# A change to a kernel

A Trainium2 kernel in raw Bass. Each change is traced through the code before it is run; then its result is given, and at the end why.

## The inputs

From the reference program:

~~~python
D_MODEL = 1024
BATCH = 1
SEQ = 1024
DEPTH = 1
D_MIX = D_MODEL
D_SSM = D_MIX // 2
SSM_GROUP = 16
N_SSM_GROUPS = D_SSM // SSM_GROUP
SSM_STATE = 64
D_ATTN = D_MIX - D_SSM
N_HEADS = 8
QK_NOPE_DIM = 64
QK_ROPE_DIM = 32
QK_HEAD_DIM = QK_NOPE_DIM + QK_ROPE_DIM
V_HEAD_DIM = D_ATTN // N_HEADS
Q_LORA_RANK = 256
KV_LORA_RANK = 128
ROPE_THETA = 10000.0
Q_BLOCK = 128
D_IN_PROJ = D_SSM + Q_LORA_RANK + KV_LORA_RANK + QK_ROPE_DIM
PEER_HEADS = 8
PEER_N_KEYS = 128
PEER_N_EXPERTS = PEER_N_KEYS * PEER_N_KEYS
PEER_TOPK = 16
PEER_QUERY_DIM = 256
PEER_HALF = PEER_QUERY_DIM // 2
TOKEN_CHUNK = 128
N_ADA = 6
EPS = 1e-6
kernel_name = 'hybrid_s5_mla_peer_block'
~~~

The reference program's inputs, by name, type and shape:

~~~text
x: float32 [1, 1024, 1024]
c: float32 [1, 1024]
positions: int32 [1, 1024]
w_ada: float32 [1, 1024, 6144]
b_ada: float32 [1, 6144]
norm_mix: float32 [1, 1024]
norm_ffn: float32 [1, 1024]
w_in: float32 [1, 1024, 928]
lam_re: float32 [1, 32, 64]
lam_im: float32 [1, 32, 64]
log_dt: float32 [1, 32]
b_re: float32 [1, 32, 64, 16]
b_im: float32 [1, 32, 64, 16]
c_re: float32 [1, 32, 16, 64]
c_im: float32 [1, 32, 16, 64]
d_skip: float32 [1, 32, 16]
w_glu: float32 [1, 512, 512]
b_glu: float32 [1, 512]
q_a_norm: float32 [1, 256]
w_uq: float32 [1, 256, 768]
kv_a_norm: float32 [1, 128]
w_ukv: float32 [1, 128, 1024]
q_norm: float32 [1, 96]
k_norm: float32 [1, 96]
out_norm_ssm: float32 [1, 512]
out_norm_attn: float32 [1, 512]
w_out: float32 [1, 1024, 1024]
w_query: float32 [1, 1024, 2048]
sub_keys: float32 [1, 2, 128, 128]
expert_down: float32 [1, 16384, 1024]
expert_up: float32 [1, 16384, 1024]
~~~

## The kernel

This version passes the check below. Parts that the changes do not touch are left out, as marked.

~~~python
import math
from contextlib import ExitStack
import numpy as np
import concourse.bass as bass
from concourse import mybir
FP32 = mybir.dt.float32
U32 = mybir.dt.uint32
I32 = mybir.dt.int32
ALU = mybir.AluOpType
ACT = mybir.ActivationFunctionType
AX = mybir.AxisListType
P = 128
D = 1024
KD = D // P
SEQ = 1024
NT = SEQ // P
# ... lines 17 to 28 left out
PH, PK, TOPK = 8, 128, 16
# ... lines 30 to 39 left out
SHIFT_M, SCALE_M, GATE_M, SHIFT_F, SCALE_F, GATE_F = 0, 8, 16, 24, 32, 40
class Chain:
    def __init__(self, eng, sem, base=0):
        self.eng, self.sem, self.base, self.n = eng, sem, base, 0
# ... lines 44 to 57 left out
def place(nc, name, shape, kb, dt=FP32):
    return nc.alloc_sbuf_tensor_at(name, shape, dt, offset=BIG + int(kb * KB))
def banks(ctx, nc, name, n):
    return [ctx.enter_context(nc.psum_tensor(f"{name}{i}", [P, 512], FP32)) for i in range(n)]
def bcast(ap, axis, shape):
    return ap.unsqueeze(axis).to_broadcast(shape)
# ... lines 64 to 72 left out
def phase_ab(nc, A, S):
    ctx = ExitStack()
    S.ident = nc.alloc_sbuf_tensor("ident", [P, P], FP32)
    S.cols = nc.alloc_sbuf_tensor("cols", [P, V_END + 3 * T2], FP32)
    S.vec = S.cols[:, 0:V_END]
    S.mod = nc.alloc_sbuf_tensor("mod", [P, 48], FP32)
    S.a_m = nc.alloc_sbuf_tensor("a_m", [P, KD], FP32)
    S.a_f = nc.alloc_sbuf_tensor("a_f", [P, KD], FP32)
    S.rope = nc.alloc_sbuf_tensor("rope", [P, 2, NT, HALF], FP32)
    S.gqk = nc.alloc_sbuf_tensor("gqk", [P, 2, DQK], FP32)
    S.gcol = nc.alloc_sbuf_tensor("gcol", [DQK, 2], FP32)
    S.eps = nc.alloc_sbuf_tensor("eps", [P, 1], FP32)
    S.ssa = nc.alloc_sbuf_tensor("ssa", [P, NT], FP32)
    S.pr_t = place(nc, "pr_t", [P, T2, P], 0)
    S.pi_t = place(nc, "pi_t", [P, T2, P], 8)
    S.toep = place(nc, "toep", [P, G, P], 16)
    S.rr = place(nc, "rr", [P, T2, L + 1, C], 32)
    S.ri = place(nc, "ri", [P, T2, L + 1, C], 41)
    S.wr = place(nc, "wr", [P, T2, NC], 50)
    S.wi = place(nc, "wi", [P, T2, NC], 58)
    S.r8 = place(nc, "r8", [P, T2, NC], 66)
# ... lines 94 to 100 left out
    S.ug = place(nc, "ug", [P, G, NC], 74)
    S.ct = place(nc, "ct_lat", [P, 3, SEQ], 90)
    S.kr = place(nc, "kr", [P, NT, DR], 102)
# ... lines 104 to 112 left out
    small = lambda *a: ctx.enter_context(nc.sbuf_tensor(*a))
# ... lines 114 to 126 left out
    st = small("stat_b", [P, NT, 4], FP32)
# ... lines 128 to 132 left out
    with ctx:
# ... lines 134 to 136 left out
        sem = lambda n: ctx.enter_context(nc.semaphore(n))
# ... lines 138 to 144 left out
        sq_ready, sq_used, std_ready, rstd_ready, row_done, xn_ready, mod_ready = (sem(f"a_{n}") for n in ("sq", "squsd", "std", "rstd", "row", "xn", "mod"))
# ... lines 146 to 174 left out
        def _(pool):
# ... lines 176 to 193 left out
            for i in range(NT):
                pool.wait_ge(cstd_ready, 2 * i + 2)
                own.step(nc.gpsimd.tensor_scalar(st[:, i, 0:2], st[:, i, 0:2], EPS, None, ALU.add))
                nc.gpsimd.tensor_tensor(st[:, i, 2:4], st[:, i, 0:2], neghalf[:], ALU.pow).then_inc(crec_ready, 1)
        @block.scalar
        def _(act):
# ... lines 200 to 212 left out
            s.activation(trig[:, 3, :], trig[:, 1, :], ACT.Sin, bias=halfpi[:], scale=-1.0).then_inc(trig_ready, 1)
# ... lines 214 to 219 left out
            act.wait_ge(sq_used, KD)
            s.activation(rx[:, 0, :], k0[:, 0:NT], ACT.Sqrt, scale=1.0 / D, bias=S.eps[:]).then_inc(std_ready, 1)
            act.wait_ge(mod_ready, 1)
            act.wait_ge(xn_ready, KD)
# ... lines 224 to 233 left out
            for i in range(NT):
                act.wait_ge(mla_done, i + 1)
                bank = (m0, m1)[i % 2]
                s.activation(junk[:, 0:QL], bank[:, 0:QL], ACT.Square, scale=QL ** -0.5, accum_out=st[:, i, 0:1]).then_inc(cstd_ready, 1)
                s.activation(junk[:, QL:], bank[:, QL:QL + KL], ACT.Square, scale=KL ** -0.5, accum_out=st[:, i, 1:2]).then_inc(cstd_ready, 1)
# ... lines 239 to 244 left out
                s.activation(S.kr[:, i, :], bank[:, QL + KL:QL + KL + DR], ACT.Copy).then_inc(c_scaled, 1)
                s.activation(cl[:, 0:QL], bank[:, 0:QL], ACT.Copy, scale=st[:, i, 2:3]).then_inc(c_scaled, 1)
                s.activation(cl[:, QL:QL + KL], bank[:, QL:QL + KL], ACT.Copy, scale=st[:, i, 3:4]).then_inc(c_scaled, 1)
            ct_evict(NT - 1)
            def k_evict(n):
                act.wait_ge(k_done, n + 1)
                s.activation(ksb[:, 4 * n:4 * n + 4, :], (k0, t0, t1, k0)[n][0:32, :].rearrange("p (t n) -> p t n", t=4), ACT.Copy).then_inc(k_out, 1)
            def u_evict(j):
                act.wait_ge(u_done, j + 1)
                s.activation(up[:, :, j, :], (u0, u1)[j % 2].rearrange("p (g c) -> p g c", c=C), ACT.Copy).then_inc(u_out, 1)
            def p_evict(m):
                act.wait_ge(p_t, m + 1)
                s.activation((S.pr_t, S.pi_t)[m // 4][:, 4 * (m % 4):4 * (m % 4) + 4, :], (t0, t1)[m % 2][:].rearrange("p (t n) -> p t n", n=P),
                             ACT.Copy).then_inc(p_out, 1)
# ... lines 259 to 265 left out
            for q in range(0, G // 4, 2):
                act.wait_ge(g_done, q + 1)
                s.activation(S.ug[:, 4 * q:4 * q + 4, :], (m0, m1, cb, k0)[q % 4][:].rearrange("p (g n) -> p g n", g=4), ACT.Copy).then_inc(g_out_a, 1)
        @block.tensor
        def _(pe):
            t = nc.tensor
            pe.wait_ge(zeroed, 3)
            for k in range(KD):
                pe.wait_ge(sq_ready, k + 1)
                for i in range(NT):
                    last = t.matmul(k0[:, i:i + 1], sqx[:, k % 2, tile(i)], ones[:, 0:1], start=k == 0 and i == 0, stop=k == KD - 1,
                                    skip_group_check=True)
# ... lines 278 to 343 left out
        def _(dve):
# ... lines 345 to 386 left out
            v.scalar_tensor_tensor(S.a_m[:], S.mod[:, SCALE_M:SCALE_M + KD], 1.0, S.vec[:, V_NM:V_NM + KD], ALU.add, ALU.mult).then_inc(mod_ready, 1)
            dve.wait_ge(mod_ready, 1)
            dve.wait_ge(xn_ready, KD)
# ... lines 390 to 438 left out
            v.tensor_tensor(eye16[:], S.ident[0:32, 0:C], S.ident[0:32, C:2 * C], ALU.add).then_inc(k_ready, 1)
# ... lines 440 to 449 left out
            v.tensor_tensor(ksb[:, :, 0:C], ksb[:, :, 0:C], tc[0][0:32], ALU.add).then_inc(k_sb, 1)
# ... lines 451 to 456 left out
            tt = [tmp[:, k, 0:T2] for k in range(4)]
# ... lines 458 to 485 left out
def phase_c(nc, A, S):
    TQ = 4
    W = TQ * NC
    S.yst = place(nc, "yst", [P, NT, KS, P], 183)
    S.ss = nc.alloc_sbuf_tensor("ss_s5", [P, NT], FP32)
# ... lines 491 to 501 left out
    with ExitStack() as ctx:
        ones = ctx.enter_context(nc.sbuf_tensor("ones_c", [P, 1], FP32))
        r0, r1, i0, i1, y0, y1, t0, t1 = banks(ctx, nc, "pcc", 8)
        sem = lambda n: ctx.enter_context(nc.semaphore(n))
# ... lines 506 to 516 left out
        def _(pe):
            t = nc.tensor
            def states(q):
                if q >= 2:
                    pe.wait_ge(s_read, q - 1)
                for coef, bank in ((S.pr_t, (r0, r1)[q % 2]), (S.pi_t, (i0, i1)[q % 2])):
                    for n in range(TQ):
                        tt = q * TQ + n
# ... lines 525 to 528 left out
            def outputs(q):
# ... lines 530 to 532 left out
                for half in range(2):
                    for n in range(4):
                        g = 2 * TQ * q + 4 * half + n
                        tt, a, nl = g // 2, g % 2, (g // 2) % TQ
                        o = (y0, y1)[half][:, n * NC:(n + 1) * NC]
                        t.matmul(o, S.toep[:, g, :], S.ug[:, g, :], start=True, stop=False)
                        t.matmul(o, S.rr[:, tt, 1:L + 1, :].rearrange("p k c -> p (k c)"),
                                 xs[:, q % 2, 0, a, nl * NC:(nl + 1) * NC], start=False, stop=False)
                        last = t.matmul(o, S.ri[:, tt, 1:L + 1, :].rearrange("p k c -> p (k c)"),
                                        xs[:, q % 2, 1, a, nl * NC:(nl + 1) * NC], start=False, stop=True)
                    last.then_inc(y_done, 1)
            def square_sums(b):
# ... lines 545 to 547 left out
                for n in range(4):
                    i = 4 * (b % 2) + n
                    last = t.matmul(t0[:, i:i + 1], squares[:, b % 2, n * P:(n + 1) * P], ones[:], start=b == 0 and n == 0,
                                    stop=b >= 6, skip_group_check=True)
# ... lines 552 to 559 left out
            for b in range(8):
                if b >= 2:
                    pe.wait_ge((tr_out_a, tr_out_d)[b % 2], b // 2)
                for n in range(4):
                    last = t.transpose((t0, t1)[b % 2][:, n * P:(n + 1) * P], S.ug[:, 4 * b + n, :], S.ident[:])
# ... lines 565 to 567 left out
            for b in range(8):
                if b >= 2:
                    pe.wait_ge((t2_out_a, t2_out_d)[b % 2], b // 2)
                for n in range(4):
                    last = t.transpose((t0, t1)[b % 2][:, n * P:(n + 1) * P],
                                       yp[:, 4 * (b % 2) + n, (b // 2) * P:(b // 2 + 1) * P], S.ident[:])
# ... lines 574 to 588 left out
        def _(dve):
            v = nc.vector
            own = S.chain(dve, "dve")
            for q in range(4):
# ... lines 593 to 600 left out
                own.mark(v.tensor_tensor(sp_[:, q % 2, 0], tv[:, 0], tv[:, 1], ALU.add))
# ... lines 602 to 606 left out
                for n in range(2):
                    v.tensor_tensor_scan(z[:, q % 2, n], quarter(S.r8, q), sp_[:, q % 2, n], 0.0, ALU.mult, ALU.add).then_inc(z_ready, 1)
# ... lines 609 to 628 left out
        def _(pool):
# ... lines 630 to 633 left out
            for q in range(4):
# ... lines 635 to 647 left out
                for a in range(2):
                    p.tensor_tensor(x3(0, a), t3(0, a), t3(1, a), ALU.subtract).then_inc(x_ready, 1)
                    p.tensor_tensor(x3(1, a), t3(2, a), t3(3, a), ALU.add).then_inc(x_ready, 1)
        @block.scalar
        def _(act):
            s = nc.scalar
            def square_and_scale(b):
# ... lines 655 to 660 left out
                s.activation(ys, ys, ACT.Copy, scale=S.vec[:, V_OS + k:V_OS + k + 1])
# ... lines 662 to 665 left out
            for b in range(0, 8, 2):
                act.wait_ge(tr_done, b + 1)
                s.activation(yp[:, :, 4 * b * C:4 * (b + 1) * C].rearrange("p i (g c) -> p i g c", c=C),
                             t0[:].rearrange("p (g i c) -> p i g c", g=4, c=C), ACT.Copy).then_inc(tr_out_a, 1)
            for b in range(0, 8, 2):
                act.wait_ge(t2_done, b + 1)
                s.activation(yt[:, b // 2, :].rearrange("p (c i) -> p i c", i=L)[:, 0:4, :],
                             t0[:].rearrange("p (i c) -> p i c", i=4), ACT.Copy).then_inc(t2_out_a, 1)
# ... lines 674 to 682 left out
def phase_d(nc, A, S):
    S.qt = place(nc, "qt", [DQK, NT, H, P], 0)
    S.kt = place(nc, "kt", [DQK, H, SEQ], 32)
    S.v = place(nc, "v", [P, NT, DS], 64)
# ... lines 687 to 697 left out
    with ExitStack() as ctx:
# ... lines 699 to 701 left out
        sem = lambda n: ctx.enter_context(nc.semaphore(n))
# ... lines 703 to 712 left out
        def _(pe):
            t = nc.tensor
            pe.wait_ge(w_in, 32)
            for it in range(NT + 1):
# ... lines 717 to 732 left out
                if 0 <= i:
# ... lines 734 to 736 left out
                    for h in range(H):
                        last = t.transpose((tq0, tq1)[h // 4][0:DQK, (h % 4) * P:(h % 4 + 1) * P], qs[:, i % 2, h, :], S.ident[:])
# ... lines 739 to 743 left out
                    for h in range(H):
                        last = t.transpose((tk0, tk1)[h // 4][0:DQK, (h % 4) * P:(h % 4 + 1) * P], kf[:, i % 2, h, :], S.ident[:])
                    last.then_inc(tk_done, 1)
        @block.scalar
        def _(act):
            s = nc.scalar
            for it in range(NT + 1):
                i = it
                if i < NT:
# ... lines 753 to 760 left out
                    for n, bank in enumerate((k0, k1)):
# ... lines 762 to 765 left out
                    s.activation(ss[:, i, 0:H], ss[:, i, 0:H], ACT.Sqrt, scale=1.0 / DQK, bias=S.eps[:]).then_inc(std, 1)
                    for n, bank in enumerate((k0, k1)):
                        kv = bank[:].rearrange("p (h n) -> p h n", h=4)
                        last = s.activation(S.v[:, i, n * 256:(n + 1) * 256].rearrange("p (h n) -> p h n", h=4), kv[:, :, DN:], ACT.Copy)
                    last.then_inc(squared, 1)
                i = it - 1
                if 0 <= i:
                    act.wait_ge(tq_done, i + 1)
                    for n, bank in enumerate((tq0, tq1)):
                        s.activation(S.qt[:, i, 4 * n:4 * n + 4, :], bank[0:DQK, :].rearrange("p (h n) -> p h n", h=4),
                                     ACT.Copy, scale=S.gcol[:, 0:1]).then_inc(q_out, 1)
                i = it
                if i < NT:
                    act.wait_ge(summed, 2 * i + 2)
                    s.activation(ss[:, i, H:], ss[:, i, H:], ACT.Sqrt, scale=1.0 / DQK, bias=S.eps[:]).then_inc(std, 1)
        @block.vector
        def _(dve):
            v = nc.vector
            own = S.chain(dve, "dve")
            for n in range(2):
                g1 = bcast(S.gqk[:, n, DN:DN + HALF], 1, [P, NT, HALF])
                g2 = bcast(S.gqk[:, n, DN + HALF:], 1, [P, NT, HALF])
                for m, (g, fn) in enumerate(((g1, 1), (g2, 0), (g2, 1), (g1, 0))):
# ... lines 789 to 791 left out
            own.mark(v.tensor_reduce(kss[:], ksq[:], AX.X, ALU.add))
            x1, x2 = S.kr[:, :, 0:HALF], S.kr[:, :, HALF:]
            for m, x in enumerate((x1, x2, x2, x1)):
# ... lines 795 to 797 left out
            own.mark(v.tensor_tensor(krr[:, :, HALF:], rk[:, 2], rk[:, 3], ALU.add))
            own.wait()
            v.tensor_copy(rk[:, 0], tab[:, 0, 0]).then_inc(tab_ready, 1)
            for it in range(NT + 1):
                i = it
                if i < NT:
                    dve.wait_ge(squared, 2 * i + 1)
                    v.tensor_reduce(ss[:, i, 0:H], sq[:, 0:H * DQK].rearrange("p (h n) -> p h n", h=H), AX.X, ALU.add).then_inc(summed, 1)
# ... lines 806 to 809 left out
                    v.tensor_tensor(qs[:, i % 2, 0:HQ, :], q0[:, 0:HQ * DQK].rearrange("p (h n) -> p h n", n=DQK),
                                    bcast(ss[:, i, 0:HQ], 2, [P, HQ, DQK]), ALU.mult).then_inc(q_scaled, 1)
                    v.tensor_tensor(qs[:, i % 2, HQ:, :], q1[:, 0:(H - HQ) * DQK].rearrange("p (h n) -> p h n", n=DQK),
                                    bcast(ss[:, i, HQ:H], 2, [P, H - HQ, DQK]), ALU.mult).then_inc(q_scaled, 1)
                    dve.wait_ge(squared, 2 * i + 2)
                    own.step(v.tensor_reduce(ss[:, i, H:], sq[:, H * DQK:].rearrange("p (h n) -> p h n", h=H), AX.X, ALU.add))
                    v.tensor_scalar(ss[:, i, H:], ss[:, i, H:], kss[:, i:i + 1], None, ALU.add).then_inc(summed, 1)
                i = it - 1
                if 0 <= i:
                    dve.wait_ge(tk_done, i + 1)
                    for n, bank in enumerate((tk0, tk1)):
# ... lines 821 to 823 left out
                if i < NT:
# ... lines 825 to 828 left out
                    for n, bank in enumerate((k0, k1)):
                        v.tensor_tensor(kf[:, i % 2, 4 * n:4 * n + 4, 0:DN], bank[:].rearrange("p (h n) -> p h n", h=4)[:, :, 0:DN],
                                        bcast(ss[:, i, H + 4 * n:H + 4 * n + 4], 2, [P, 4, DN]), ALU.mult).then_inc(k_scaled, 1)
        @block.gpsimd
        def _(pool):
# ... lines 834 to 836 left out
            for i in range(NT):
# ... lines 838 to 841 left out
                for m, x in enumerate((x1, x2, x2, x1)):
                    own.mark(p.tensor_tensor(rt[:, m], x, bcast(tab[:, 0, m, i, :], 1, [P, H, HALF]), ALU.mult))
                own.wait()
                p.tensor_tensor(x1, rt[:, 0], rt[:, 1], ALU.subtract).then_inc(q_roped, 1)
                p.tensor_tensor(x2, rt[:, 2], rt[:, 3], ALU.add).then_inc(q_roped, 1)
                pool.wait_ge(k_scaled, 2 * (i + 1))
                p.tensor_tensor(kf[:, i % 2, :, DN:], bcast(krr[:, i, :], 1, [P, H, DR]),
                                bcast(ss[:, i, H:], 2, [P, H, DR]), ALU.mult).then_inc(k_roped, 1)
def phase_ef(nc, A, S):
    FIRST, R, NA, PARTS = 2, 9, 16, 6
# ... lines 852 to 854 left out
    TASKS = NT * PH
# ... lines 856 to 858 left out
    h2 = place(nc, "h2", [P, NT, D], 0)
    wout_of = [place(nc, "wout_a", [P, KD, D], 88), place(nc, "wout_b", [P, KD, D], 32)]
    rows_of = [place(nc, "rows_a", [P, 3, D], 120), place(nc, "rows_b", [P, 3, D], 64)]
    part_a = place(nc, "part_a", [P, 2, D], 136)
    part_b = place(nc, "part_b", [P, D], 76)
    x2_a = place(nc, "x2_a", [P, 2, D], 168)
    x2_b = place(nc, "x2_b", [P, D], 160)
    pair = [place(nc, f"pair{r}", [P, 2 * D], 80 + 8 * r if r < 7 else 127 + 8 * r)[:] for r in range(R)]
    pex = [place(nc, f"pex{n}", [P, SEQ], kb) for n, kb in enumerate((136, 160, 164))]
    pts = place(nc, "pts", [P, SEQ], 140)
    ya = place(nc, "ya", [P, DS], 144)
    junk = place(nc, "junk_e", [P, DS], 146)
    mask = place(nc, "mask", [P, P], 148)
# ... lines 872 to 878 stand in the diff
    skt = place(nc, "skt", [P, 2, PK], 179)
    hot = place(nc, "hot", [P, 2, TOPK, TOPK], 180)
# ... lines 881 to 887 stand in the diff
    GROUP_OF = {t: q for q, group in enumerate(GROUPS) for t in group}
    def asked_at(t):
        if t < 2:
            return -1
        if t < PH:
            return 4 if t == 2 else 15 + 12 * (t - 3)
        if t < 3 * PH:
            return 215 + 11 * (t - 16) if t < 18 else 258 + 12 * (t - 18)
        return 16 * t - 56
    def found_at(t):
        if t < 2:
            return 4 if t else -1
        if PH <= t < 2 * PH:
            return 80 + 14 * (t - PH)
        return asked_at(t) + 6
    def staged_row(t):
        return t - PH if PH <= t < 2 * PH else PH + t % 2
    def staged_before(t):
        return {2 * PH: PH - 2, 2 * PH + 1: PH - 1}.get(t, -1 if t < 2 or PH <= t < 2 * PH else t - 2)
    ASKED = {asked_at(group[0]): q for q, group in enumerate(GROUPS) if asked_at(group[0]) >= 0 and q >= 2}
# ... lines 908 to 911 left out
    TURNED = {asked_at(PH * i) - 4: i for i in range(2, NT)}
    BATCHES = [(t, t + 1) for t in range(PH)] + [(t, t + 2) for t in range(PH, TASKS, 2)]
# ... lines 914 to 925 left out
    for b, (first, end) in enumerate(BATCHES):
        if b >= 1:
            found = max(found_at(end - 1) + PARTS, taken + 1)
            taken = min((n for n in AT_EXP if found <= n <= found + 8), default=found)
            WEIGHED[taken] = b
    LAST = {items[m][0]: n for n, m in AT_VALUES.items() if items[m][1] == H - 1}
    AT_NORMAL = {n + 1: i for i, n in LAST.items()}
    AT_SQUARE = {n + 2: i for i, n in LAST.items()}
    AT_BACK = {n + 3: i for i, n in LAST.items()}
# ... lines 935 to 940 stand in the diff
        rsum = small("rsum", [P, NT * H], FP32)
        top_v = small("top_v", [P, 2, TOPK], FP32)
        top_i = small("top_i", [P, 2, TOPK], U32)
        top_f = small("top_f", [P, 2, TOPK], FP32)
        best = small("best", [P, 2 * PH, TOPK], FP32)
# ... lines 946 to 950 left out
        idx = small("idx_g", [P, 2 * PH, TOPK], U32)
        g = small("g", [P, 2 * PH, TOPK], FP32)
        gs = small("gs", [P, 2 * PH], FP32)
        a = small("a", [P, NA], FP32)
        ga = small("ga", [P, NA], FP32)
        w = small("w", [P, NA], FP32)
# ... lines 957 to 959 left out
        pa = ctx.enter_context(nc.psum_tensor("acc_a", [P, D], FP32))
        pb = ctx.enter_context(nc.psum_tensor("acc_b", [P, D], FP32))
        tt = ctx.enter_context(nc.psum_tensor("turns", [P, D], FP32))
        accs = (pa, pb)
        ob, qs = banks(ctx, nc, "pef", 2)
        sem = lambda n: ctx.enter_context(nc.semaphore(n))
        mask_ready, at_done, top_ready, exp_done, pt_done = sem("e_mask"), sem("e_s"), sem("e_top"), sem("e_exp"), sem("e_pt")
        tt_out, pv_done, ya_ready, tr_done = sem("e_tto"), sem("e_pv"), sem("e_ya"), sem("e_tr")
        wout_in, x_in, rows_done, rows_out, rows_in = sem("f_w"), sem("f_x"), sem("f_rd"), sem("f_ro"), sem("f_rin")
        sk_in, sk_t, sk_out, iota_made = sem("f_sk"), sem("f_skt"), sem("f_sko"), sem("f_iota")
        rs_std, rs_ready, h2_ready = sem("f_std"), sem("f_rs"), sem("f_h2")
        a_done, b_done, a_out, b_read, x2_ready, std2_ready, rs2_ready = sem("f_ad"), sem("f_bd"), sem("f_ao"), sem("f_br"), sem("f_x2"), sem("f_std2"), sem("f_rs2")
# ... lines 972 to 981 stand in the diff
        probs = lambda m: pex[0][:, (m % 2) * 512:(m % 2) * 512 + 512] if items[m][0] < 4 else pex[m % 3][:]
        x2_of = lambda i: x2_a[:, i] if i < FIRST else x2_b[:]
        rows = lambda i, r: rows_of[i >= FIRST][:, r]
        part = lambda i: part_a[:, i] if i < FIRST else part_b[:]
        def hold(eng, s, value):
# ... lines 987 to 989 left out
        def _(sp):
# ... lines 991 to 1002 left out
            sp.wait_ge(rows_out, 3)
            sp.dma_start(rows_kept, rows_of[0][:]).then_inc(rows_in, 16)
            for i in range(FIRST):
                sp.wait_ge(x2_ready, i + 1)
                sp.dma_start(out[i], x2_a[:, i]).then_inc(spilled, 16)
            for h in range(1, PH):
                sp.wait_ge(q_done, h + 1)
                for n in range(2):
                    sp.dma_start(pieces[:, n], wp[2 * h + n]).then_inc(piece_in[n], 16)
            sp.wait_ge(q_done, PH + 1)
            sp.wait_ge(spilled, 16 * FIRST)
            sp.dma_start(x2s[:], out[0]).then_inc(x2s_in, 16)
            sp.wait_ge(fin_ready, 1)
            sp.dma_start(out[0], h2[:, 0, :]).then_inc(stored, 16)
            sp.dma_start(x2s[:], out[1]).then_inc(x2s_in, 16)
# ... lines 1018 to 1027 left out
            for i in range(FIRST, NT):
                sp.wait_ge(x2_ready, i + 1)
                sp.dma_start(out[i], x2_b[:]).then_inc(spilled, 16)
                if i + 1 < NT:
                    sp.wait_ge(spilled, 16 * (i + 1))
# ... lines 1033 to 1039 left out
            sp.wait_ge(spilled, 16 * NT)
            for i in range(1, NT):
                sp.wait_ge(fin_ready, i + 1)
                sp.dma_start(out[i], h2[:, i, :]).then_inc(stored, 16)
                if i + 1 < NT:
                    sp.dma_start(x2s[:], out[i + 1]).then_inc(x2s_in, 16)
            sp.wait_ge(stored, 16 * NT)
        @block.gpsimd
        def _(pool):
# ... lines 1049 to 1056 left out
            own.step(p.tensor_scalar(rs[:, 0, :], S.ss[:], 1.0 / DS, EPS, ALU.mult, ALU.add))
            p.tensor_tensor(rs[:, 0, :], rs[:, 0, :], neghalf[:], ALU.pow).then_inc(rs_ready, 1)
            def root_attn(i):
                pool.wait_ge(rs_std, i + 1)
                own.step(p.tensor_scalar(rs[:, 1, i:i + 1], S.ssa[:, i:i + 1], EPS, None, ALU.add))
                p.tensor_tensor(rs[:, 1, i:i + 1], rs[:, 1, i:i + 1], neghalf[:, 0:1], ALU.pow).then_inc(rs_ready, 1)
            def root_x2(i):
                pool.wait_ge(std2_ready, i + 1)
                own.step(p.tensor_scalar(rs[:, 2, i:i + 1], ss2[:, i:i + 1], EPS, None, ALU.add))
# ... lines 1066 to 1070 left out
            for n in range(SLOTS):
# ... lines 1072 to 1081 left out
                if k == 0:
                    hold(pool, idx_ready, t + 1)
                if n >= R:
                    hold(pool, up_used, n + 1 - R)
                p.indirect_dma_start(pair[n % R], None, A["experts"],
                                     bass.IndirectOffsetOnAxis(ap=idx[:, t % (2 * PH), k:k + 1], axis=0)).then_inc(pair_in[n % R], 16)
# ... lines 1088 to 1098 stand in the diff
            def row(r):
                if r >= 1:
                    pe.wait_ge(rows_out, r)
                for k in range(KD):
                    last = t.transpose(pa[:, k * P:(k + 1) * P], row_cols[r][:, k:k + 1].to_broadcast([P, P]), S.ident[:])
                last.then_inc(rows_done, 1)
            def turn_keys():
                pe.wait_ge(sk_in, 16)
                for n in range(2):
                    last = t.transpose(qs[:, n * PK:(n + 1) * PK], sk[:, n, :], S.ident[:])
                last.then_inc(sk_t, 1)
            def at_scores(m):
# ... lines 1111 to 1113 left out
                elif m == EARLY:
                    pe.wait_ge(b_read, FIRST)
# ... lines 1116 to 1120 left out
                for b in range(0, (i + 1) * P, 512):
                    end = min(b + 512, (i + 1) * P)
                    diagonal = end == (i + 1) * P
                    if diagonal:
                        t.matmul(sc[:, i * P:end], S.ident[:], mask[:], start=True, stop=False, skip_group_check=True)
                    last = t.matmul(sc[:, b:end], S.qt[:, i, h, :], S.kt[:, h, b:end], start=not diagonal, stop=True, skip_group_check=True)
                last.then_inc(at_done, 1)
            def at_turn(m):
# ... lines 1129 to 1131 left out
                for b in range(i + 1):
                    last = t.transpose(half(tt, m)[:, b * P:(b + 1) * P], probs(m)[:, b * P:(b + 1) * P], S.ident[:])
                last.then_inc(pt_done, 1)
                evicted["act"] += 1
                pts_out[m] = evicted["act"]
            def at_values(m):
                i, h = items[m]
                pe.wait_ge(tt_out, pts_out[m])
# ... lines 1140 to 1145 left out
            def at_back(i):
                pe.wait_ge(ya_ready, i + 1)
                turns_free()
                for k in range(KS):
                    last = t.transpose(tt[:, k * P:(k + 1) * P], ya[:, k * P:(k + 1) * P], S.ident[:])
                last.then_inc(tr_done, 1)
                evicted["act"] += 1
                yat_out[i] = evicted["act"]
            def project_ssm(i, parts=(0, 1)):
                pe.wait_ge(wout_in, 16 if i < FIRST else 32)
                if i == 0:
                    pe.wait_ge(rows_out, 3)
# ... lines 1158 to 1169 left out
            def project_att(i, parts=(0, 1)):
                pe.wait_ge(tt_out, yat_out[i])
                if i == 0:
                    pe.wait_ge(top_ready, EARLY)
                elif i < FIRST:
                    pe.wait_ge(b_read, i)
                else:
                    turns_free()
                o = pb if i < FIRST else tt
# ... lines 1179 to 1182 left out
                if 1 in parts:
                    last.then_inc(b_done, 1)
                    evicted["dve"] = i + 1
            def turn(i):
                pe.wait_ge(h2_ready, i + 1)
                turns_free()
                for k in range(KD):
                    last = t.transpose(tt[:, k * P:(k + 1) * P], h2[:, i, k * P:(k + 1) * P], S.ident[:])
                last.then_inc(t_done, 1)
                evicted["act"] += 1
                turned_out[i] = evicted["act"]
            def queries(q, parts=(0, 1)):
                group = GROUPS[q]
                head = group[0] % PH
                at_, to = group[0] // PH, group[-1] // PH
                if 0 in parts:
                    pe.wait_ge(tt_out, turned_out[to])
# ... lines 1200 to 1205 left out
                for n in parts:
                    if q <= PH:
# ... lines 1208 to 1212 left out
                    for k in range(KD):
                        last = t.matmul(view(qs[:, n * wide:(n + 1) * wide]), weight[:, k, :], h2t[:, :, k, :] if WIDE(q) else h2t[:, min(to, 1), k, :],
                                        start=k == 0, stop=k == KD - 1)
                if 1 in parts:
                    last.then_inc(q_done, 1)
# ... lines 1218 to 1224 left out
            def add_up(n):
                i = n // P
                if n == 0:
                    pe.wait_ge(a_out, FIRST)
                elif n % P == 0 and i < 3:
                    pe.wait_ge(acc_read, i)
                elif n == 3 * P:
# ... lines 1232 to 1250 stand in the diff
                if m + 1 < EARLY:
                    at_scores(m + 1)
                if m >= 1:
                    at_values(m - 1)
                at_turn(m)
# ... lines 1256 to 1274 left out
            for n in range(SLOTS):
# ... lines 1276 to 1287 left out
                        project_att(PROJECT[n - 4 - part_], (part_,))
                if n in TURNED:
                    turn(TURNED[n])
                if n in ASKED:
                    queries(ASKED[n], (0,) if WIDE(ASKED[n]) else (0, 1))
                if n - 2 in ASKED and WIDE(ASKED[n - 2]):
# ... lines 1294 to 1303 stand in the diff
            own = S.chain(act, "act")
            def at_exp(m):
                i, h = items[m]
                act.wait_ge(top_ready, m + 1)
                n = (i + 1) * P
                s_.activation(probs(m)[:, 0:n], probs(m)[:, 0:n], ACT.Exp, scale=-1.0, bias=top[:, m:m + 1],
                              accum_out=rsum[:, m:m + 1]).then_inc(exp_done, 1)
            def at_square(i):
                act.wait_ge(ya_ready, i + 1)
                s_.activation(junk[:], ya[:], ACT.Square, scale=DS ** -0.5, accum_out=S.ssa[:, i:i + 1]).then_inc(rs_std, 1)
            def project_ssm(i):
# ... lines 1315 to 1322 left out
                s_.activation(part(i), (pa if i < FIRST else pb)[:], ACT.Copy, scale=rs[:, 0, i:i + 1]).then_inc(a_out, 1)
            def square(i):
                act.wait_ge(x2_ready, i + 1)
                s_.activation(h2[:, i], x2_of(i), ACT.Square, scale=D ** -0.5, accum_out=ss2[:, i:i + 1]).then_inc(std2_ready, 1)
            def turned(i):
                act.wait_ge(t_done, i + 1)
                if i >= 2:
                    act.wait_ge(q_done, GROUP_OF[PH * i - 1] + 1)
                s_.activation(h2t[:, min(i, 1)].rearrange("p k n -> p (k n)"), tt[:], ACT.Copy).then_inc(tt_out, 1)
            def queried(q):
                act.wait_ge(q_done, q + 1)
# ... lines 1334 to 1337 left out
                s_.activation(to, qs[:, 0:2 * P * len(GROUPS[q])], ACT.Copy).then_inc(q_out, 1)
            def scored(q):
                act.wait_ge(s_done, q + 1)
                if q == 1:
                    act.wait_ge(spilled, 16 * FIRST)
                for m, task in enumerate(GROUPS[q]):
                    if staged_before(task) >= 0:
                        act.wait_ge(s_read, staged_before(task) + 1)
                    last = s_.activation(staged[:, staged_row(task)].rearrange("p a n -> p (a n)"), qs[:, 2 * m * PK:2 * (m + 1) * PK], ACT.Copy)
                last.then_inc(s_out, 1)
            def softened(batch):
                act.wait_ge(less_ready, batch + 1)
                first, end = BATCHES[batch]
                at_, to = first % (2 * PH), (end - 1) % (2 * PH) + 1
                s_.activation(g[:, at_:to, :], g[:, at_:to, :], ACT.Exp).then_inc(exp_ready, 1)
            def gelu(n):
                k = (n // TOPK) % (2 * PH)
                act.wait_ge(dotted, n + 1)
                s_.activation(ga[:, n % NA:n % NA + 1], a[:, n % NA:n % NA + 1], ACT.Gelu_apprx_tanh).then_inc(ga_ready, 1)
# ... lines 1357 to 1363 stand in the diff
                    act.wait_ge(sk_t, 1)
                    s_.activation(skt[:].rearrange("p a n -> p (a n)"), qs[:, 0:2 * PK], ACT.Copy).then_inc(sk_out, 1)
                if m % H == 3 and m >= H:
                    at_square(m // H - 1)
            at_square(FIRST - 1)
            project_ssm(0)
# ... lines 1370 to 1382 left out
            for n in range(SLOTS):
                if n % TOPK == 0:
                    need = 1 + max(b for b, (first, end) in enumerate(BATCHES) if first <= n // TOPK)
# ... lines 1386 to 1407 left out
        def _(dve):
# ... lines 1409 to 1411 left out
            def row_out(r):
                dve.wait_ge(rows_done, r + 1)
                v.tensor_copy(rows_of[0][:, r], pa[:]).then_inc(rows_out, 1)
            def at_top(m):
# ... lines 1416 to 1419 left out
                if m == 4 * H:
                    dve.wait_ge(q_done, PH + 1)
# ... lines 1422 to 1428 left out
            def at_turned(m):
# ... lines 1430 to 1436 left out
                v.tensor_copy(half(pts, m)[:, 0:n], half(tt, m)[:, 0:n]).then_inc(tt_out, 1)
            def at_back(i):
                dve.wait_ge(tr_done, i + 1)
                v.tensor_tensor(yat[:, i, 0], tt[:, 0:DS].rearrange("p (k n) -> p k n", n=P),
                                bcast(S.vec[:, V_OA:V_OA + KS], 2, [P, KS, P]), ALU.mult).then_inc(tt_out, 1)
            def at_normal(i):
# ... lines 1443 to 1447 left out
                v.tensor_tensor(ya[:].rearrange("p (h n) -> p h n", h=H), ob[:].rearrange("p (h n) -> p h n", h=H),
                                bcast(rsum[:, i * H:(i + 1) * H], 2, [P, H, DV]), ALU.mult).then_inc(ya_ready, 1)
            def combine(i):
# ... lines 1451 to 1454 left out
                v.scalar_tensor_tensor(pt, (pb if i < FIRST else tt)[:], rs[:, 1, i:i + 1], pt, ALU.mult, ALU.add).then_inc(b_read, 1)
                dve.wait_ge(b_read, i + 1)
                if i == 0:
                    dve.wait_ge(rows_out, 3)
# ... lines 1459 to 1461 left out
            def add_x(i):
                dve.wait_ge(x_in, 16 * max(FIRST, i + 1))
                v.tensor_tensor(x2_of(i), x2_of(i), part(i), ALU.add).then_inc(x2_ready, 1)
            def make_h2(i):
                dve.wait_ge(rs2_ready, i + 1)
                own.step(v.scalar_tensor_tensor(h2[:, i], x2_of(i), rs[:, 2, i:i + 1], rows(i, 1), ALU.mult, ALU.mult))
            def shift_h2(i):
                v.tensor_tensor(h2[:, i], h2[:, i], rows(i, 2), ALU.add).then_inc(h2_ready, 1)
# ... lines 1470 to 1479 left out
            def find_sums(task):
                b = best[:, task % (2 * PH), :]
                own.wait()
                own.mark(v.tensor_copy(top_f[:], top_i[:]))
                v.tensor_tensor(cand[:], bcast(top_v[:, 0, :], 2, [P, TOPK, TOPK]), bcast(top_v[:, 1, :], 1, [P, TOPK, TOPK]),
                                ALU.add).then_inc(s_read, 1)
# ... lines 1486 to 1488 left out
            def find_more_sums(task):
                b = best[:, task % (2 * PH), :]
# ... lines 1491 to 1497 left out
            def find_keys(task):
# ... lines 1499 to 1501 left out
                for n in range(2):
                    own.mark(v.tensor_tensor(hot[:, n], bcast(part_f[:, n, :], 2, [P, TOPK, TOPK]),
                                             bcast(iota_f[:], 1, [P, TOPK, TOPK]), ALU.is_equal))
            def find_experts(task):
                own.wait()
                for n in range(2):
                    own.mark(v.tensor_tensor(hot[:, n], hot[:, n], bcast(top_f[:, n, :], 1, [P, TOPK, TOPK]), ALU.mult))
                own.wait()
                own.step(v.tensor_reduce(key[:], hot[:], AX.X, ALU.add))
                if task >= 2 * PH:
                    dve.wait_ge(up_used, TOPK * (task - 2 * PH + 1))
                v.scalar_tensor_tensor(idx[:, task % (2 * PH), :], key[:, 0, :], float(PK), key[:, 1, :], ALU.mult, ALU.add).then_inc(idx_ready, 1)
# ... lines 1514 to 1524 left out
            def weigh_less(batch):
                first, end = BATCHES[batch]
                at_, to = first % (2 * PH), (end - 1) % (2 * PH) + 1
                b = best[:, at_:to, :]
                v.tensor_tensor(g[:, at_:to, :], b, b[:, :, 0:1].to_broadcast([P, end - first, TOPK]), ALU.subtract).then_inc(less_ready, 1)
            def weigh(batch):
                first, end = BATCHES[batch]
                at_, to = first % (2 * PH), (end - 1) % (2 * PH) + 1
                dve.wait_ge(exp_ready, batch + 1)
                own.step(v.tensor_reduce(gs[:, at_:to], g[:, at_:to, :], AX.X, ALU.add))
                own.step(v.reciprocal(gs[:, at_:to], gs[:, at_:to]))
                v.tensor_tensor(g[:, at_:to, :], g[:, at_:to, :], bcast(gs[:, at_:to], 2, [P, end - first, TOPK]), ALU.mult).then_inc(g_ready, 1)
            def dot(n):
                dve.wait_ge(pair_in[n % R], 16 * (n // R + 1))
# ... lines 1539 to 1554 stand in the diff
                    at_top(m + 1)
                if m % H == 1 and m >= H:
                    at_normal(m // H - 1)
                at_turned(m)
                if m in (1, 5, 9):
                    row_out(m // 4)
# ... lines 1561 to 1577 left out
            for n in range(SLOTS):
# ... lines 1579 to 1593 left out
                if n - 13 in PROJECT:
                    make_h2(PROJECT[n - 13])
                if n - 14 in PROJECT:
                    shift_h2(PROJECT[n - 14])
                if n in WEIGHED:
                    own.wait()
# ... lines 1600 to 1605 stand in the diff
                    close(END[n - 3])
            finish(NT - 1)
            close(NT - 1)
INS = ['x', 'x_t', 'c', 'cols', 'pos_cols', 'w_ada_t', 'w_in', 's5_cb', 'd_cols', 'gain_cols',
       'w_glu', 'w_uq', 'w_ukv', 'q_norm', 'k_norm', 'w_out', 'w_query_t', 'sub_keys', 'experts']
def program(nc, A):
    S = Store(nc)
    for phase in (phase_ab, phase_c, phase_d, phase_ef):
        phase(nc, A, S)
def lay_out(inputs):
# ... lines 1616 to 1629 left out
    laid["w_query_t"] = at["w_query"][0].reshape(KD, P, 2 * PH, PK).transpose(2, 1, 0, 3).reshape(2 * PH, P, KD * PK)
    laid["experts"] = np.concatenate([at["expert_down"][0], at["expert_up"][0]], axis=1)
    return laid
def kernel(**inputs):
# ... lines 1634 to 1642 left out
    A["out"] = nc.dram_tensor("out_0_dram", (1, SEQ, D), FP32, kind="ExternalOutput").ap()
# ... lines 1644 to 1646 left out
~~~

## The check

Each version is built for the chip and then run in the instruction-level simulator with its race detector on. The run must end, and the outputs must be finite and agree with the reference within bounds. A version can fail by a data race, a semaphore race, a deadlock, NaN or inf, wrong values, a read of memory that it has not written, or a refusal by the build. The simulator fills memory that was never written with NaN and refuses most reads of bytes that still belong to an earlier tile.

## Change 1, to the kernel above

~~~diff
--- before.py
+++ after.py
@@ -872,7 +872,8 @@
     qt_pair = place(nc, "qt_pair", [P, 2, 2, P], 149)
     pieces = place(nc, "pieces", [P, 2, KD, PK], 152)
     x2s = place(nc, "x2s", [P, D], 152)
-    gated = place(nc, "gated", [P, KD, P], 156)
+    grow = place(nc, "grow", [P, D], 156)
+    diag = place(nc, "diag", [P, P], 199)
     h2t = place(nc, "h2t", [P, 2, KD, P], 160)
     staged = place(nc, "staged", [P, 10, 2, PK], 168)
     cand = place(nc, "cand", [P, TOPK, TOPK], 178)
@@ -881,7 +882,7 @@
     sk = place(nc, "sk", [P, 2, PK], 180)
     qt_one = place(nc, "qt_one", [P, 2, P], 182)
     wq = [place(nc, f"wq{n}", [P, 4, KD, PK], kb) for n, kb in enumerate((136, 32, 48, 64))]
-    row_cols = (S.mod[:, GATE_M:GATE_M + KD], S.a_f[:], S.mod[:, SHIFT_F:SHIFT_F + KD])
+    row_cols = (S.mod[:, GATE_M:GATE_M + KD], S.a_f[:], S.mod[:, SHIFT_F:SHIFT_F + KD], S.mod[:, GATE_F:GATE_F + KD])
     yst_kept = nc.dram_tensor("yst_kept", (P, NT - FIRST, KS, P), FP32, kind="Internal").ap()
     rows_kept = nc.dram_tensor("rows_kept", (P, 3, D), FP32, kind="Internal").ap()
     GROUPS = [(0,), (PH,)] + [(h, PH + h) for h in range(1, PH)] + [(t,) for t in range(2 * PH, TASKS)]
@@ -935,6 +936,7 @@
     PROJECT = {191 + 10 * (i - FIRST): i for i in range(FIRST, NT)}
     ACC = (0, 0, 0, 1, 0, 1, 0, 1)
     END = {P * (i + 1) + (1 if i < 2 else 8): i for i in range(NT - 1)}
+    GATE_ROW_AT = P - 2
     with ExitStack() as ctx:
         small = lambda *a: ctx.enter_context(nc.sbuf_tensor(*a))
         top = small("top", [P, NT * H], FP32)
@@ -972,10 +974,10 @@
         piece_in = [sem(f"g_piece{n}") for n in range(2)]
         wq_in = [sem(f"g_wq{n}") for n in range(4)]
         pair_in = [sem(f"g_pair{n}") for n in range(R)]
-        dotted, up_used, w_ready, ga_ready, scaled = sem("g_dot"), sem("g_upused"), sem("g_w"), sem("g_ga"), sem("g_sc")
+        dotted, up_used, w_ready, ga_ready, diag_ready = sem("g_dot"), sem("g_upused"), sem("g_w"), sem("g_ga"), sem("g_dg")
         less_ready, exp_ready, idx_ready, g_ready = sem("g_less"), sem("g_exp"), sem("g_idx"), sem("g_gate")
         t_done, q_done, q_out, s_done, s_out, s_read = (sem(f"g_{n}") for n in ("t", "q", "qo", "s", "so", "sr"))
-        acc_read, fin_ready, stored, spilled, x2s_in, back_done = (sem(f"g_{n}") for n in ("acc", "fin", "st", "spill", "x2s", "back"))
+        acc_read, fin_ready, stored, spilled, x2s_in = (sem(f"g_{n}") for n in ("acc", "fin", "st", "spill", "x2s"))
         block = ctx.enter_context(nc.Block())
         tile = lambda i: slice(i * P, (i + 1) * P)
         half = lambda buf, m: buf[:, (m % 2) * 512:(m % 2) * 512 + 512] if items[m][0] < 4 else buf[:]
@@ -1088,11 +1090,11 @@
         @block.tensor
         def _(pe):
             t = nc.tensor
-            evicted = {"act": 0, "dve": 0, "closed": 0}
+            evicted = {"act": 0, "dve": 0, "gate_row": 0}
             waited = dict(evicted)
             turned_out, yat_out, pts_out = {}, {}, {}
             def turns_free():
-                for name, s in (("act", tt_out), ("dve", b_read), ("closed", fin_ready)):
+                for name, s in (("act", tt_out), ("dve", b_read), ("gate_row", rows_out)):
                     if evicted[name] > waited[name]:
                         pe.wait_ge(s, evicted[name])
                         waited[name] = evicted[name]
@@ -1232,19 +1234,17 @@
                     pe.wait_ge(a_out, NT)
                 elif n % P == 0:
                     pe.wait_ge(acc_read, i - 1)
-                pe.wait_ge(scaled, n + 1)
-                for k in range(KD):
-                    last = t.matmul(accs[ACC[i]][:, k * P:(k + 1) * P], pair[n % R][:, D + k * P:D + (k + 1) * P], S.ident[:],
-                                    is_transpose=True, start=n % P == 0 and k % 4 == 0, stop=n % P == P - 1,
-                                    skip_group_check=True)
+                pe.wait_ge(diag_ready, n + 1)
+                for m in range(2):
+                    last = t.matmul(accs[ACC[i]][:, m * 512:(m + 1) * 512], diag[:], pair[n % R][:, D + m * 512:D + (m + 1) * 512],
+                                    start=n % P == 0, stop=n % P == P - 1, skip_group_check=True)
                 last.then_inc(up_used, 1)
-            def turn_back(i):
-                pe.wait_ge(acc_read, i + 1)
+            def gate_row():
                 turns_free()
                 for k in range(KD):
-                    last = t.transpose(tt[:, k * P:(k + 1) * P], gated[:, k, :], S.ident[:])
-                last.then_inc(back_done, 1)
-                evicted["closed"] = i + 1
+                    last = t.transpose(tt[:, k * P:(k + 1) * P], row_cols[3][:, k:k + 1].to_broadcast([P, P]), S.ident[:])
+                last.then_inc(rows_done, 1)
+                evicted["gate_row"] = 4
             row(0)
             at_scores(0)
             for m in range(EARLY):
@@ -1294,10 +1294,9 @@
                     queries(ASKED[n - 2], (1,))
                 if n in SCORED:
                     scores(SCORED[n])
-                if n - 2 in END:
-                    turn_back(END[n - 2])
+                if n == GATE_ROW_AT:
+                    gate_row()
                 add_up(n)
-            turn_back(NT - 1)
         @block.scalar
         def _(act):
             s_ = nc.scalar
@@ -1357,7 +1356,9 @@
                 act.wait_ge(ga_ready, n + 1)
                 s_.activation(w[:, n % NA:n % NA + 1], ga[:, n % NA:n % NA + 1], ACT.Copy, scale=g[:, k, n % TOPK:n % TOPK + 1]).then_inc(w_ready, 1)
                 act.wait_ge(w_ready, n + 1)
-                s_.activation(pair[n % R][:, D:], pair[n % R][:, D:], ACT.Copy, scale=w[:, n % NA:n % NA + 1]).then_inc(scaled, 1)
+                if n >= 1:
+                    act.wait_ge(up_used, n)
+                s_.activation(diag[:], S.ident[:], ACT.Copy, scale=w[:, n % NA:n % NA + 1]).then_inc(diag_ready, 1)
             for m in range(EARLY):
                 at_exp(m)
                 if m == 2:
@@ -1539,16 +1540,19 @@
                 down = pair[n % R][:, 0:D]
                 v.scalar_tensor_tensor(down, down, 1.0, h2[:, n // P, :], ALU.mult, ALU.mult,
                                        accum_out=a[:, n % NA:n % NA + 1]).then_inc(dotted, 1)
+            def gate_row_out():
+                dve.wait_ge(rows_done, 4)
+                dve.wait_ge(q_done, PH + 1)
+                v.tensor_copy(grow[:], tt[:]).then_inc(rows_out, 1)
             def finish(i):
                 dve.wait_ge(up_used, P * (i + 1))
                 if i == 0:
-                    dve.wait_ge(q_done, PH + 1)
-                v.tensor_tensor(gated[:], accs[ACC[i]][:].rearrange("p (k n) -> p k n", n=P),
-                                bcast(S.mod[:, GATE_F:GATE_F + KD], 2, [P, KD, P]), ALU.mult).then_inc(acc_read, 1)
+                    dve.wait_ge(rows_out, 4)
+                v.tensor_tensor(h2[:, i, :], accs[ACC[i]][:], grow[:], ALU.mult).then_inc(acc_read, 1)
             def close(i):
-                dve.wait_ge(back_done, i + 1)
+                dve.wait_ge(acc_read, i + 1)
                 dve.wait_ge(x2s_in, 16 * (i + 1))
-                v.tensor_tensor(h2[:, i, :], tt[:], x2s[:], ALU.add).then_inc(fin_ready, 1)
+                v.tensor_tensor(h2[:, i, :], h2[:, i, :], x2s[:], ALU.add).then_inc(fin_ready, 1)
             at_top(0)
             for m in range(EARLY):
                 if m + 1 < EARLY:
@@ -1600,6 +1604,8 @@
                     weigh_less(WEIGHED[n])
                 if n - 2 in WEIGHED:
                     weigh(WEIGHED[n - 2])
+                if n == GATE_ROW_AT + 1:
+                    gate_row_out()
                 if n in END:
                     finish(END[n])
                 if n - 3 in END:
~~~

### Trace

1. The diff, in order.
   - `gated` [P,KD,P] at 156 becomes `grow` [P,D] at 156. `diag` [P,P] is new at 199.
   - `row_cols` gains GATE_F. `GATE_ROW_AT` = 126.
   - Semaphore `diag_ready` replaces `scaled`; `back_done` is gone.
   - `turns_free` follows `rows_out` instead of `fin_ready`.
   - `add_up`: eight transposes become two 512-column matmuls with `diag` stationary.
   - `turn_back` goes; `gate_row` writes `tt` at slot 126.
   - `gelu` writes `diag` instead of scaling the upper half of the pair in place.
   - `gate_row_out` copies `tt` to `grow` at slot 127. `finish` writes `h2[:, i]`; `close` adds `x2s` in place.

2. Space. `grow` takes 4 KiB, 156 to 160, as `gated` did. `pair[8]` sits at 127 + 64 = 191 and is 8 KiB long, so it ends at 199. `diag` is 128 × 4 = 512 bytes, 199 to 199.5, and overlaps no pair. `yst` at 183 with 16 KiB also ends at 199, so the highest printed extent grows by 512 bytes. The definition of `BIG` is left out, so the total cannot be formed. This stays a residual risk of build refusal.

3. Meaning of the new matmul. The stationary operand is `diag` [K=128 tokens, M=128], the moving one is the up half [K=128 tokens, N=512]. lhsT.T @ rhs gives w[p]·up[p, :], which is token-major. Each half m covers 512 fp32, one 2 KiB bank, and each acc tensor has two banks. `start=n % P == 0` is set for both banks at n=0, 128, ..., so each bank is opened once per tile. At n=1..127 the matmuls accumulate, and `stop` comes at 127. The old form needed `k % 4 == 0` because four outputs shared a bank; now one output fills it. Operands are fp32 in SBUF and output is PSUM, all legal.

4. Who orders the up half for PE? ACT no longer touches it. PE waits `diag_ready` n+1. ACT reached that increment after `w_ready` n+1, after `ga_ready` n+1, after `dotted` n+1, and DVE's `dot` waits `pair_in[n % R]` at 16·(n//R+1). The landed DMA is therefore ordered before the PE read by a chain. The refill of the slot holds on `up_used` n+1-R, incremented by the last matmul of that slot; matmuls complete in program order according to the Trainium skill's TensorE page. At n=9 the hold is 1, so slot 0 has been consumed. The chain closes both ways.

5. Can `diag` be overwritten while PE loads it? At n=0 there is no earlier reader. At n=1 ACT waits `up_used` 1, at n=500 it waits 500, at n=1023 it waits 1023. Both matmuls of n-1 are complete each time. The read of `w` follows the wait on `w_ready`. Copy of `S.ident` with a per-partition scale writes every byte of `diag`, so nothing stale or unwritten is read. Closed.

6. Does the new ACT wait close a cycle? ACT at slot n now needs `add_up(n-1)`. At n=129 it needs `up_used` 129, hence `add_up(128)`. That waits `acc_read` 1, made by `finish(0)` at DVE slot 129, which waits `up_used` 128. PE has issued slot 127 by then, so that wait is met, provided DVE can reach the end of slot 129. It needs nothing of ACT's `gelu(129)` in printed code. The same holds at 257 for `finish(1)`: `add_up(256)` waits `acc_read` 2. For i=4, `add_up(512)` waits `acc_read` 3, made at slot 392. The placement of ACT's softmax, turn and attention work (lines 1386 to 1407) is left out; a PE wait on an ACT item placed after a later `gelu` would deadlock, and no printed line shows one.

7. `gate_row` on PE. Row counts: three rows before raise `rows_done` and `rows_out` to 3. `turns_free` first waits for any earlier eviction of `tt`. Eight transposes write `tt`, and the last raises `rows_done` to 4. DVE waits 4, copies `tt`, and raises `rows_out` to 4; `evicted["gate_row"] = 4` makes the next `turns_free` wait for it. `turn`, `at_back` and the later `project_att` call it; the opening of `at_turn` is left out. The other printed `rows_out` waits ask for at most 3 and the count only grows, all from DVE in order, so there is no ambiguous meeting. The slot lag from PE 126 to DVE 127 equals the removed lag from `END + 2` to `END + 3`. A DVE attention wait inside slot 127 could matter, but those slots are left out.

8. Values of the row. The input is `row_cols[3][:, k:k+1]` broadcast to [P,P]; its transpose holds mod[j] at column j on every partition. That matches the token-major accumulator multiplied by `grow`. The old per-partition gate fitted the transposed layout, so both sides change together.

9. `grow` against `pieces`, which covers 152 to 160. The last piece load is for h=7, before query group 8. `gate_row_out` waits `q_done` PH+1 = 9, meaning groups 0 to 8 have consumed theirs. Group 8 is asked at 15 + 12·4 = 63, well before 126, so the wait is satisfiable. `x2s` ends at 156 and touches only the first half. `finish(0)` waits `rows_out` 4 before reading `grow`; later tiles follow it on DVE.

10. Early write of `h2[:, i]`. Its readers include `dot` for slots of tile i, `turn(i)`, and the final store. `finish(i)` waits `up_used` P·(i+1), which implies every dot of that tile through diag, w and gelu. `turn(i)` precedes the tile's queries and indices. The store waits `fin_ready` from `close`. `close` waits `acc_read` i+1 on DVE's own write, the semaphore the skill's VectorE page asks for in a same-engine read after write. `finish` takes one PSUM input and one SBUF input, legal.

11. Accumulator reuse and tail. At 128 and 256 PE waits for the DVE reader before reopening `pa`; tiles 3, 5 and 7 use `pb`. Removing `turn_back` drops its wait on `acc_read`, but `close` no longer reads `tt`, so nothing relied on it there. The last `finish(7)` waits 1024, which PE reaches without a trailing block.

12. Weighing. No printed fault emerges. The riskiest new access is the single-buffered `diag` write, closed by `act.wait_ge(up_used, n)` and `pe.wait_ge(diag_ready, n + 1)`. What remains is the tighter ACT to PE coupling with hidden slot placement, then the 512 bytes above 199. The forecast is a pass.

Verdict before the run: it passes the check (chance of passing: 74 in 100).

### Result

The version passed the check. It also gave the right result on a Trainium2 chip.

## Why change 1 passed

A near version failed with a data race:

~~~text
RaceCondition: Single-core race (core 0)
WRITE(wq0_2726) without proper synchronization with prior op WRITE(diag2_2718) which is Activation instruction #920, but this WRITE is only synchronized with Activation instructions through #917. The current op is SDMA packets on HWDGE queue of SP (qSPDynamicHW) engines 0,1,2,3,4,5,6,7,8,9,10,11,12,13,14,15 (#105 on engine 0).
Prior Instruction I-15467 : ACT Activation wait:S[g_upused]>=186 out=[dt.float32@diag2_2718_set:[[128, 128], [1, 128]]] in=[dt.float32@ident_set:[[128, 128], [1, 128]], 0, dt.float32@w_set+12:[[16, 128], [1, 1]], 0] func=ActivationFunctionType.Copy  update:S[g_dg]++1
[cut]
~~~

From that version to this one:

~~~diff
--- before.py
+++ after.py
@@ -874,6 +874,5 @@
     x2s = place(nc, "x2s", [P, D], 152)
     grow = place(nc, "grow", [P, D], 156)
-    diag = [place(nc, f"diag{n}", [P, P], kb)[:] for n, kb in enumerate((148.5, 151, 151.5))]
-    ND = len(diag)
+    diag = place(nc, "diag", [P, P], 199)
     h2t = place(nc, "h2t", [P, 2, KD, P], 160)
     staged = place(nc, "staged", [P, 10, 2, PK], 168)
@@ -1238,5 +1237,5 @@
                 pe.wait_ge(diag_ready, n + 1)
                 for m in range(2):
-                    last = t.matmul(accs[ACC[i]][:, m * 512:(m + 1) * 512], diag[n % ND], pair[n % R][:, D + m * 512:D + (m + 1) * 512],
+                    last = t.matmul(accs[ACC[i]][:, m * 512:(m + 1) * 512], diag[:], pair[n % R][:, D + m * 512:D + (m + 1) * 512],
                                     start=n % P == 0, stop=n % P == P - 1, skip_group_check=True)
                 last.then_inc(up_used, 1)
@@ -1358,7 +1357,7 @@
                 s_.activation(w[:, n % NA:n % NA + 1], ga[:, n % NA:n % NA + 1], ACT.Copy, scale=g[:, k, n % TOPK:n % TOPK + 1]).then_inc(w_ready, 1)
                 act.wait_ge(w_ready, n + 1)
-                if n >= ND:
-                    act.wait_ge(up_used, n + 1 - ND)
-                s_.activation(diag[n % ND], S.ident[:], ACT.Copy, scale=w[:, n % NA:n % NA + 1]).then_inc(diag_ready, 1)
+                if n >= 1:
+                    act.wait_ge(up_used, n)
+                s_.activation(diag[:], S.ident[:], ACT.Copy, scale=w[:, n % NA:n % NA + 1]).then_inc(diag_ready, 1)
             for m in range(EARLY):
                 at_exp(m)
~~~

The single `diag` could most easily have broken through its address or its reuse. `place(nc, "diag", [P, P], 199)` covers 199 to 199.5 KiB. `pair[8]` starts at 127 + 64 = 191 and ends at 199, and `wq0` covers 136 to 152, so no printed DMA target reaches it. Reuse is held by `act.wait_ge(up_used, n)`, which makes both matmuls of slot n-1 finish first, and by `pe.wait_ge(diag_ready, n + 1)`.

The near version placed its three buffers at 148.5, 151 and 151.5, in the gaps left by `mask` and `qt_pair`. `wq0` is [P, 4, KD, PK], 16 KiB from 136, so all three lay inside it. The message names the pair: SP's DMA write of `wq0` against ACT's write of `diag2`, with ACT ordered only through #917 while the write is #920. `wait:S[g_upused]>=186` is n + 1 - 3, so n = 188; 188 % 3 = 2 and 188 % 16 = 12 agree with `diag2` and `w_set+12`. That wait orders ACT against PE and does nothing for the SP load.

The rule comes from the message and the `place` lines: buffers sharing bytes need an ordering between their writers. The move to 199 removes the sharing. One buffer instead of three is not what cured the race.

The trace in hindsight. The forecast was right. Step 2 decided the address against `pair[8]` and `yst`, both ending at 199, and step 5 decided the reuse. Step 2 compared `diag` only with those; it never set it against `wq`, the weight loads that caught the near version. Step 7 is false in "The other printed `rows_out` waits ask for at most 3": `finish(0)` waits for 4, harmlessly, as step 9 itself says. The pass settles the doubts about build space and about the hidden ACT and DVE slot placement in steps 2, 6 and 7, all of which rested on left-out lines.

To carry over. When a change adds a buffer at a hand-chosen address, compute its byte range against every `place` extent, large late-loaded weight buffers included. Where ranges meet, check that one buffer's last reader is done before the other's next write, and that the other buffer's DMA and the new writer are ordered, the later one waiting for the earlier, because a wait guarding the buffer's own reuse does not by itself order that DMA.
